# A change to a kernel

A Trainium2 kernel in Tile. Each change is traced through the code before it is run; then its result is given, and at the end why.

## The inputs

From the reference program:

~~~python
D_MODEL = 1024
BATCH = 1
SEQ = 1024
DEPTH = 1
DEC_BATCH = 8
DEC_SEQ = 4
PAST_LEN = 2048
PAGE_SIZE = 128
D_MIX = D_MODEL
D_CONV = D_MIX // 4
CONV_WIDTH = 31
H_HGRN = 4
DK_HGRN = 128
D_HGRN = D_MIX // 2
DV_HGRN = D_HGRN // H_HGRN
HGRN_CHUNK = 64
HEAD_DIM = 64
D_ATTN = D_MIX - D_CONV - D_HGRN
H_ATTN = D_ATTN // HEAD_DIM
KV_HEADS = 2
GROUP = H_ATTN // KV_HEADS
WINDOW = 128
ATTN_BLOCK = 128
NUM_BUCKETS = 32
MAX_DISTANCE = 128
D_FF = 4 * D_MODEL
N_MOD = 6
EPS = 1e-6
IN_SIZES = (D_CONV, D_CONV, H_HGRN * DK_HGRN, H_HGRN * DK_HGRN, D_HGRN, D_HGRN,
            D_ATTN, KV_HEADS * HEAD_DIM, KV_HEADS * HEAD_DIM)
IN_WIDTH = sum(IN_SIZES)
kernel_name = "hymba_conv_hgrn2_swa_adaln_step"
_drawn_inputs = setup_inputs
def setup_inputs(seed: int = 0) -> dict:
    key = jax.random.key(seed)
    ks = jax.random.split(key, 26)
    f32 = jnp.float32
    def nrm(k, shape, scale=1.0):
        return scale * jax.random.normal(k, shape, f32)
    w_buf = min(WINDOW, PAST_LEN)
    return {
        "x_prompt": nrm(ks[0], (BATCH, SEQ, D_MODEL)),
        "x_sample": nrm(ks[1], (DEC_BATCH, DEC_SEQ, D_MODEL)),
        "cache_conv": nrm(ks[2], (DEPTH, DEC_BATCH, CONV_WIDTH - 1, D_CONV), 0.5),
        "state_hgrn": nrm(ks[3], (DEPTH, DEC_BATCH, H_HGRN, DK_HGRN, DV_HGRN), 0.5),
        "cache_swa_k": nrm(ks[4], (DEPTH, DEC_BATCH, w_buf, KV_HEADS, HEAD_DIM)),
        "cache_swa_v": nrm(ks[5], (DEPTH, DEC_BATCH, w_buf, KV_HEADS, HEAD_DIM)),
        "c_prompt": nrm(ks[6], (BATCH, D_MODEL)),
        "c_sample": nrm(ks[7], (DEC_BATCH, D_MODEL)),
        "rel_bias": nrm(ks[8], (NUM_BUCKETS, H_ATTN), 0.5),
        "w_ada": nrm(ks[9], (DEPTH, D_MODEL, N_MOD * D_MODEL), 0.5 * D_MODEL ** -0.5),
        "b_ada": nrm(ks[10], (DEPTH, N_MOD * D_MODEL), 0.02),
        "norm_mix_g": 1 + nrm(ks[11], (DEPTH, D_MODEL), 0.05),
        "w_in": nrm(ks[12], (DEPTH, D_MODEL, IN_WIDTH), D_MODEL ** -0.5),
        "conv_w": nrm(ks[13], (DEPTH, CONV_WIDTH, D_CONV), CONV_WIDTH ** -0.5),
        "conv_b": nrm(ks[14], (DEPTH, D_CONV), 0.02),
        "conv_ln_g": 1 + nrm(ks[15], (DEPTH, D_CONV), 0.05),
        "conv_ln_b": nrm(ks[16], (DEPTH, D_CONV), 0.02),
        "hgrn_lb": nrm(ks[17], (DEPTH, H_HGRN * DK_HGRN), 0.5),
        "hgrn_norm_g": 1 + nrm(ks[18], (DEPTH, DV_HGRN), 0.05),
        "attn_sinks": nrm(ks[19], (DEPTH, H_ATTN), 0.5),
        "w_out": nrm(ks[20], (DEPTH, D_MIX, D_MODEL), D_MIX ** -0.5),
        "norm_mlp_g": 1 + nrm(ks[21], (DEPTH, D_MODEL), 0.05),
        "w_up": nrm(ks[22], (DEPTH, D_MODEL, D_FF), D_MODEL ** -0.5),
        "w_down": nrm(ks[23], (DEPTH, D_FF, D_MODEL), D_FF ** -0.5),
        "final_g": 1 + nrm(ks[24], (D_MODEL,), 0.05),
    }
def setup_inputs(seed=0):
    import zlib
    import numpy as np
    out = dict(_drawn_inputs(seed))
    spreads = {}
    factors = {'rel_bias': 16.349,
     'conv_b': 8.0,
     'conv_ln_g': 8.0,
     'conv_ln_b': 44.129,
     'hgrn_norm_g': 8.0,
     'attn_sinks': 64.0,
     'norm_mlp_g': 4.067}
    for name, (base, spread) in spreads.items():
        noise = np.random.default_rng([zlib.crc32(name.encode()), seed]).standard_normal(out[name].shape)
        drawn = base * np.exp(spread * noise) if base else spread * noise
        out[name] = __import__('jax').numpy.asarray(drawn.astype(out[name].dtype))
    for name, factor in factors.items():
        out[name] = (out[name] * factor).astype(out[name].dtype)
    return out
~~~

## The kernel

This version passes the check below. Parts that the changes do not touch are left out, as marked.

~~~python
from contextlib import ExitStack
import numpy as np
import concourse.bass as bass
import concourse.tile as tile
from concourse import mybir
from concourse.masks import make_identity
from concourse._compat import with_exitstack
F32 = mybir.dt.float32
F32R = mybir.dt.float32r
U8 = mybir.dt.uint8
AF = mybir.ActivationFunctionType
ALU = mybir.AluOpType
# ... lines 13 to 15 left out
P = 128
D = 1024
KD = D // P
NP = 1024
NB = 8
NI = 4
NS = NB * NI
T = NP + NS
CW = 352
NCH = T // CW
SP = NP - 2 * CW
FF = 4096
HT = T // 2
HC = HT // 2
SEQ = (2, 1, 6, 7, 4, 5, 3)
CONV = 31
EPS = 1e-6
NEG = -1e30
NC = 9
LW = 383
TZ = 32 * 384
@with_exitstack
def kernel_body(
# ... lines 39 to 45 stand in the diff
    cp = pool(ctx, name="cp", bufs=1)
    big = pool(ctx, name="big", bufs=1)
    rp = pool(ctx, name="rp", bufs=2)
    sm = pool(ctx, name="sm", bufs=2)
    dp = pool(ctx, name="dp", bufs=1, space=DRAM)
    wpool = pool(ctx, name="wpool", bufs=11)
    p1 = ExitStack()
    ps_o = pool(p1, name="ps_o", bufs=5, space=PSUM)
    ps_a = pool(p1, name="ps_a", bufs=1, space=PSUM)
    ps_g = pool(p1, name="ps_g", bufs=2, space=PSUM)
    hx = pool(p1, name="hx", bufs=1)
    hp = pool(p1, name="hp", bufs=7)
    vp = pool(p1, name="vp", bufs=1)
    load = nc.sync.dma_start
    store = nc.sync.dma_start
    mm = nc.tensor.matmul
    tr = nc.tensor.transpose
    stt = nc.vector.scalar_tensor_tensor
    ts = nc.vector.tensor_scalar
    tt = nc.vector.tensor_tensor
    vcopy = nc.vector.tensor_copy
    scopy = nc.scalar.copy
    act = nc.scalar.activation
    def psum(src, tag, shape):
        n = int(np.prod(shape[1:]))
        v = src.tile([P, 512], F32, tag=tag, name="ps" + tag)[: shape[0], :n]
        return v.rearrange("p (a b) -> p a b", b=shape[2]) if len(shape) == 3 else v
    pso = lambda shape: psum(ps_o, "o", shape)
    psg = lambda shape: psum(ps_g, "g", shape)
    pa_bank = ps_a.tile([P, 512], F32, name="pa_bank")
    def bc3(ap, n):
        return ap.unsqueeze(2).to_broadcast([ap.shape[0], ap.shape[1], n])
    def bcm(ap, n):
        return ap.unsqueeze(1).to_broadcast([ap.shape[0], n, ap.shape[1]])
    def v3(ap, b):
        return ap.rearrange("p (a b) -> p a b", b=b)
    def W(n=T, p=P):
        return wpool.tile([P, T], F32, tag="W", name="W")[:p, :n]
    def H(n=516, p=P):
        return hp.tile([P, 516], F32, tag="H", name="H")[:p, :n]
    def HR(n, p=P):
        return hp.tile([P, 516], F32R, tag="H", name="HR")[:p, :n]
    def S(n, p=P, tag=None):
        return sm.tile([P, n], F32, tag=tag or f"s{n}", name="s")[:p]
    cst = W(D, 9)
    load(cst[0:1, :], c_prompt)
    load(cst[1:9, :], c_sample)
    ident = cp.tile([P, P], F32, name="ident")
    make_identity(nc, ident)
    ones = cp.tile([P, P], F32, name="ones")
    nc.vector.memset(ones, 1.0)
    id32 = cp.tile([P, 32], F32, name="id32")
    for j in range(4):
        nc.vector.tensor_copy(id32[j * 32 : j * 32 + 32, :], ident[j * 32 : j * 32 + 32, j * 32 : j * 32 + 32])
    mhalf = cp.tile([P, 16], F32, name="mhalf")
    nc.vector.memset(mhalf, -0.5)
    big_m = big.tile([P, KD, T], F32, name="big_m")
    hh = hx.tile([P, KD, T], F32R, name="hh")
    hl = hx.tile([P, KD, T], F32R, name="hl")
    mod = cp.tile([P, 48, 9], F32, name="mod")
    s1 = cp.tile([P, KD, 9], F32, name="s1")
    s2 = cp.tile([P, KD, 9], F32, name="s2")
    xsp = dp.tile([P, KD, T], F32, name="xsp")
    def keep_clock(n):
        pw = pso([P, P])
        for _ in range(n):
            mm(pw, lhsT=ident, rhs=ident, start=True, stop=True)
    def rms_rstd(rstd, ss, inv):
        nc.gpsimd.tensor_scalar(out=rstd, in0=ss, scalar1=inv, scalar2=EPS, op0=ALU.mult, op1=ALU.add)
        nc.gpsimd.tensor_tensor(out=rstd, in0=rstd, in1=mhalf[: rstd.shape[0], : rstd.shape[1]], op=ALU.pow)
    def ring_load(parts, n):
        raw = rp.tile([P, D], F32, tag="wr", name="wr")
        for lo, hi, src in parts:
            load(v3(raw, n)[:, :, lo:hi], src)
        return raw
    def ring(parts, n, raw=None):
        raw = raw or ring_load(parts, n)
        wh = rp.tile([P, D], F32R, tag="wh", name="wh")
        wl = rp.tile([P, D], F32R, tag="wl", name="wl")
        scopy(wh, raw)
        tt(out=wl, in0=raw, in1=wh.bitcast(F32), op=ALU.subtract)
        return v3(wh, n), v3(wl, n)
    wcol = lambda w, n0, n1: w[0, :, n0:n1].rearrange("(k p) n -> p k n", p=P)
    def gemm(pt, wh, wl, order, rhs, c, first=True, last=True):
        for i, k in enumerate(order):
            a, b = rhs(k, c)
            mm(pt, lhsT=wh[:, k, :], rhs=a, start=(first and i == 0), stop=False)
            mm(pt, lhsT=wh[:, k, :], rhs=b, start=False, stop=False)
            mm(pt, lhsT=wl[:, k, :], rhs=a, start=False, stop=(last and i == len(order) - 1))
# ... lines 135 to 141 stand in the diff
    vec = lambda nm, i=0: vT[:, vo[nm] + i : vo[nm] + i + 1]
    nc.gpsimd.memset(cT, 0.0)
    pc = pso([P, KD, 9])
    for k in range(KD):
        tr(pc[:, k, :], cst[:, k * P : (k + 1) * P], ident[:9, :9])
    cth = v3(H(KD * 9), 9)
    act(cth, pc, AF.Tanh, scale=0.5)
    ts(out=cth, in0=cth, scalar1=0.5, scalar2=0.5, op0=ALU.mult, op1=ALU.add)
# ... lines 150 to 156 stand in the diff
    nc.vector.memset(tabl, 1.0)
    oneh = H(384, 33)
    masks = cp.tile([P, 5, 32], U8, name="masks")
    mraw = H(160)
    vo = {}
    def small_loads():
        load(fold, c_fold)
        load(brow, b_ada[0].rearrange("(a p) -> a p", p=P))
# ... lines 165 to 172 stand in the diff
        for ct in range(2):
            load(vrow[r : r + CONV, :], conv_w[0, :, ct * P : (ct + 1) * P])
            vo[f"cw{ct}"] = r
            r += CONV
            yield
        load(tabl[0:32, :], rel_bias)
        load(oneh, c_onehot)
        yield
        load(snk, sinks[0:1, :].to_broadcast([P, 4]))
        for h in range(4):
            load(snr[h * 32 : h * 32 + 32, :], sinks[0:1, h : h + 1].to_broadcast([32, 1]))
            yield
        load(mraw, c_mask.rearrange("p a b -> p (a b)"))
        yield
    hlg = lambda ct: half[:, ct : ct + 1]
    hlb = lambda ct: half[:, 2 + ct : 3 + ct]
    hhg = half[:, 4:5]
    def ada_early(p):
        st = {}
        def load_raw(q):
            st[q] = W(D).rearrange("p (b k n) -> p b k n", b=2, k=2)
            for i in range(2):
                c0 = i * D + p * 256
                load(st[q][:, i], w_ada[0, q * 256 : (q + 1) * 256, c0 : c0 + 256].rearrange("(k p) n -> p k n", p=P))
        def unit(q):
            pa, pm = pa_bank[:, 0:256], v3(pa_bank[:, 256:292], 18)
            if q < 4:
                if q not in st:
                    load_raw(q)
                for j in range(4):
                    mm(pa[j * 32 : j * 32 + 32, :], lhsT=cT[:, q * 2 + j % 2, :], rhs=st[q][:, j // 2, j % 2, :], start=(q == 0), stop=(q == 3))
                if q == 3:
                    st["m"] = H(256)
                    scopy(st["m"], pa)
            else:
                for i in range(2):
                    mm(pm[:, i, :], lhsT=st["m"][:, i * P : (i + 1) * P], rhs=fold, start=True, stop=True)
                for i in range(2):
                    b = slice(i * 8 + p * 2, i * 8 + p * 2 + 2)
                    tt(out=mod[:, b, :], in0=pm[:, :, i * 9 : i * 9 + 9], in1=bc3(bT[:, b], 9), op=ALU.add)
        return [lambda q=q: unit(q) for q in range(5)], [lambda q=q: load_raw(q) for q in range(4)]
    def ada_block(B):
        pa, pm = pa_bank[:, 0:256], v3(pa_bank[:, 256:512], P)
        st = {}
        def unit(k):
            raw = rp.tile([P, D], F32, tag="ar", name="ar", bufs=1) if k % 2 == 0 else vp.tile([P, D], F32, tag="ar2", name="ar2", bufs=1)
            load(raw, w_ada[0, k * P : (k + 1) * P, B * D : (B + 1) * D])
            for j in range(4):
                mm(pa[j * 32 : j * 32 + 32, :], lhsT=cT[:, k, :], rhs=raw[:, j * 256 : (j + 1) * 256], start=(k == 0), stop=(k == KD - 1))
            if k == KD - 1:
                st["m"] = H(256)
                scopy(st["m"], pa)
        def last():
            for i in range(2):
                tr(pm[:, i, :], st["m"][:, i * P : (i + 1) * P], ident)
            for i in range(2):
                b = slice(B * 8 + i, B * 8 + 8, 2)
                tt(out=mod[:, b, :], in0=v3(pm[:, i, :], 32)[:, :, 0:9], in1=bc3(bT[:, b], 9), op=ALU.add)
        return [lambda k=k: (unit(k), unit(k + 1)) for k in range(0, KD, 2)] + [last]
    xts, dgs = {}, {}
    conv_s = [vp.tile([P, NB, 34], F32, name=f"as{ct}") for ct in range(2)]
    VT = lambda: vp.tile([P, T], F32, tag="V", name="V", bufs=3)
    def x_load(t):
        n = P if t < 8 else NS
        xts[t] = VT()[:n, :D] if t < 3 else W(D, n)
        load(xts[t], x_prompt[0, t * P : (t + 1) * P, :] if t < 8 else x_sample.rearrange("b i d -> (b i) d"))
    def x_tile(t):
        n = P if t < 8 else NS
        xt = xts[t]
        ss, rs = S(1, n, "xss"), S(1, n, "xrs")
        act(hh[:n, t % 2 * 4 : t % 2 * 4 + 4, 2 * CW : 2 * CW + 256], v3(xt, 256), AF.Square, accum_out=ss)
        rms_rstd(rs, ss, 1.0 / D)
        dgs[t] = conv_s[t % 4 // 2].rearrange("p a b -> p (a b)")[:n, t % 2 * P : t % 2 * P + n]
        nc.gpsimd.tensor_scalar(out=dgs[t], in0=ident[:n, :n], scalar1=rs, scalar2=None, op0=ALU.mult)
        for g in range(2):
            px = pso([P, 4, n])
            for k in range(4):
                kk = g * 4 + k
                tr(px[:, k, :], xt[:, kk * P : (kk + 1) * P], ident[:n, :n])
            (scopy if g == 0 and t % 2 else vcopy)(big_m[:, g * 4 : g * 4 + 4, t * P : t * P + n], px)
    def rstd_bc(c):
        pb = pso([P, CW])
        lo, hi = c * CW, (c + 1) * CW
        for t in range(NC):
            a, b = max(lo, t * P), min(hi, t * P + P)
            if a < b:
                dg = dgs[t]
                mm(pb[:, a - lo : b - lo], lhsT=ones[: dg.shape[0], :], rhs=dg[:, a - t * P : b - t * P], start=True, stop=True)
        return pb
    def mod_sample(sv, pb, s, sh, ks, eng=None):
# ... lines 263 to 265 left out
        b4 = lambda v: v[:, ks, 1:9].unsqueeze(3).to_broadcast([P, sv.shape[1], NB, NI])
# ... lines 267 to 272 left out
    def modulate(c, pb, s, sh, tmp, sv, k0=0, k1=KD, xh={}, eng=None):
# ... lines 274 to 278 left out
        for k in range(k0, k1 + 1):
# ... lines 280 to 294 left out
            if k > k0:
                v, hi, lo = v0[k - 1][:, :n], hh[:, k - 1, a].bitcast(F32), hl[:, k - 1, a]
# ... lines 297 to 306 left out
        stt(out=s1[:, a, :], in0=mod[:, 8 + 2 * i : 10 + 2 * i, :], scalar=1.0,
            in1=bc3(vT[:, vo["nmix"] + 2 * i : vo["nmix"] + 2 * i + 2], 9), op0=ALU.add, op1=ALU.mult)
# ... lines 309 to 325 left out
    def proj_units(parts, evac, key=None):
# ... lines 327 to 333 left out
        src = [(lo, hi, wcol(w_in, n0, n0 + hi - lo)) for lo, hi, n0 in parts]
# ... lines 335 to 338 left out
        def quarters(c):
            pt = (psg if c == 0 else pso)([P, CW])
# ... lines 341 to 346 left out
    def lazy(f):
        box = []
        def get():
            if not box:
                box.append(f())
            return box[0]
# ... lines 353 to 434 left out
        while not all(k in done for k in keys):
# ... lines 436 to 454 left out
        for _ in range(30):
# ... lines 456 to 467 left out
        ts(out=pr, in0=ap[:, 0:NP], scalar1=w(0), scalar2=vec("cb", ct), op0=ALU.mult, op1=ALU.add)
        ts(out=sa, in0=asm[:, :, 0:NI], scalar1=w(0), scalar2=vec("cb", ct), op0=ALU.mult, op1=ALU.add)
# ... lines 470 to 487 left out
    def s_conv_ln():
        yield from need("taps0", "taps1")
        for t in range(NC):
# ... lines 491 to 495 left out
            st, ag, rs = S(6, n, "bst"), S(2, n, "bag"), S(1, n, "brs")
# ... lines 497 to 502 left out
            pb = pso([P, 2, n])
# ... lines 504 to 527 left out
    def s_hgrn(h):
# ... lines 529 to 543 left out
        tt(out=Q[:, :NP], in0=Q[:, :NP], in1=f[:, :NP], op=ALU.mult)
# ... lines 545 to 608 left out
        for g in range(2):
            po = pso([P, 4, P])
            ss, rs = S(4, P, "oss"), S(4, P, "ors")
# ... lines 612 to 626 left out
        for g in range(2):
            pt = pso([P, 4 * P])
# ... lines 629 to 637 left out
    def s_hgrn_sample(p):
# ... lines 639 to 651 left out
        tt(out=As, in0=lev(), in1=bcm(ident[:NS, :NS], 2), op=ALU.mult)
        tt(out=q_, in0=q_, in1=f_, op=ALU.mult)
# ... lines 654 to 670 left out
        tt(out=kx[:, :, 1, :], in0=k_, in1=kh.bitcast(F32), op=ALU.subtract)
# ... lines 672 to 713 left out
        pt = pso([NS, 2, P])
        for i in range(2):
            mm(pt[:, i, :], lhsT=id32, rhs=osb[:, i, :], start=True, stop=True)
        ss, rs = S(2, NS, "pss"), S(2, NS, "prs")
# ... lines 718 to 721 left out
        tt(out=ob, in0=pt, in1=bc3(rs, P), op=ALU.mult)
# ... lines 723 to 733 left out
    def s_attn():
# ... lines 735 to 753 left out
        def soft(c, kv, psc):
# ... lines 755 to 760 left out
            nm, den = S(2, P, "nm"), S(2, P, "den")
# ... lines 762 to 807 left out
    def s_attn_sample():
# ... lines 809 to 824 left out
        tt(out=v3(ssc[:, :NP], P), in0=bcm(bs[:, 0:128], NB), in1=bc3(bmk, P), op=ALU.add)
        tt(out=v3(ssc[:, NP:T], NI), in0=bcm(bs[:, 128:132], NB), in1=bc3(bmk, NI), op=ALU.add)
# ... lines 827 to 845 left out
        nm, dn, ex, rc = (S(1, P, t) for t in ("snm", "sdn", "sex", "src"))
        nc.vector.reduce_max(out=nm, in_=ssc, axis=AX.X)
        ts(out=nm, in0=nm, scalar1=snr, scalar2=-1.0, op0=ALU.max, op1=ALU.mult)
        act(ssc, ssc, AF.Exp, bias=nm, accum_out=dn)
        act(ex, snr, AF.Exp, bias=nm)
        tt(out=dn, in0=dn, in1=ex, op=ALU.add)
        nc.vector.reciprocal(rc, dn)
        ts(out=ssc, in0=ssc, scalar1=rc, scalar2=None, op0=ALU.mult)
        yield
        osm = qsm
        for g in range(3):
# ... lines 857 to 866 left out
            scopy(pT[:w], pp[:w])
            yield
            pos = pso([P, 2, NS])
            for h in range(4):
                kv, pr = h // 2, h % 2
                d = slice(kv * 64, kv * 64 + 64)
                for i in range(n):
                    l = vc[:, i, d] if g < 2 else vas[:, d]
                    mm(pos[pr * 64 : pr * 64 + 64, kv, :], lhsT=l, rhs=pT[:w, i, h * 32 : h * 32 + 32],
# ... lines 876 to 882 left out
        scopy(big_m[:, 6:8, NP:T], osm)
# ... lines 884 to 886 left out
    with order:
        smalls = small_loads()
        rb = W()
        ada_e, ada_r = [], []
        for p in range(4):
            a, b = ada_early(p)
            ada_e.append(a)
            ada_r.append(b)
        xh = {}
        parts = [u[NCH + 1](c) for c in range(NCH) for u in u_cg]
        def small_step(n):
            for _ in range(n):
                next(smalls, None)
        def vec_step(dst, src, n):
            pv = pso([P, n])
            tr(pv, src, ident[:n, :n])
            scopy(dst, pv)
        def rb_step(c):
            scopy(rb[:, c * CW : (c + 1) * CW], rstd_bc(c))
        def xh_step(c):
            a = slice(c * CW, (c + 1) * CW)
            for k in range(3):
                if c == 0:
                    xh[k] = VT()
                tt(out=xh[k][:, a], in0=big_m[:, k, a], in1=rb[:, a], op=ALU.mult)
# ... lines 912 to 915 left out
        def mod_step(p, c):
            modulate(c, rb[:, c * CW : (c + 1) * CW], s1, 0, lambda: H(CW),
                     v3(H(2 * NS), NS) if c == NCH - 1 else None, 2 * p, 2 * p + 2, xh, nc.gpsimd)
# ... lines 919 to 935 left out
        vec_step(bT, brow, 48)
        x_load(5)
        small_step(2)
        x_load(6)
        small_step(2)
        u_cg[1][NCH + 2]()
        small_step(4)
        small_step(2)
        x_load(7)
        x_tile(0)
        x_tile(1)
        x_tile(2)
# ... lines 948 to 954 stand in the diff
        ada_step(0, 3)
        ada_step(0, 4)
        keep_clock(2)
        x_tile(3)
        ada_step(1, 0)
        u_cg[1][NCH]()
        mod_step(0, 0)
        next(parts[1], None)
        x_tile(4)
        x_tile(5)
        rb_step(1)
        next(parts[0], None)
# ... lines 967 to 1020 left out
        last_load = store(xsp[:, 4, :], big_m[:, 4, :])
    ctx.enter_context(tc.issue_after(last_load.ins))
    vcopy(masks, v3(mraw, 32))
    for k in (5, 0, 1, 6, 7, 2, 3):
        store(xsp[:, k, :], big_m[:, k, :])
    ts(out=half, in0=vT[:, vo["lg"] : vo["lg"] + 5], scalar1=0.5, scalar2=None, op0=ALU.mult)
    lb6 = cp.tile([P, 6, 4], F32, name="lb6")
    lbt, lbe, lbA, lbB, lbC, lbN = (lb6[:, i, :] for i in range(6))
    raw_lb = vT[:, vo["hlb"] : vo["hlb"] + 4]
    tt(out=lbt, in0=raw_lb, in1=raw_lb, op=ALU.subtract)
    act(lbe, lbt, AF.Exp)
    nc.vector.reciprocal(lbt, lbe)
    tt(out=lbe, in0=lbe, in1=lbt, op=ALU.mult)
    tt(out=lbt, in0=lbe, in1=lbe, op=ALU.subtract)
    ts(out=lbB, in0=lbt, scalar1=-0.5, scalar2=0.5, op0=ALU.mult, op1=ALU.add)
    tt(out=lbA, in0=lbt, in1=lbB, op=ALU.add)
    ts(out=lbC, in0=lbA, scalar1=-1.0, scalar2=1.0, op0=ALU.mult, op1=ALU.add)
    ts(out=lbN, in0=lbB, scalar1=-1.0, scalar2=None, op0=ALU.mult)
# ... lines 1039 to 1046 left out
    for B in range(2, 6):
        u = ada_block(B)
        ada_l.append(u[0] if prev is None else lambda f=prev, g=u[0]: (f(), g()))
        ada_l += u[1:-1]
        prev = u[-1]
    ada_l.append(prev)
    slots = list(range(3, len(dense) - 4))
    at = {}
    for i, u in enumerate(ada_l):
        at.setdefault(slots[int((i + 0.5) * len(slots) / len(ada_l))], []).append(u)
    plan = []
    for i, d in enumerate(dense):
        plan.append(d)
        plan += [(ada_w, u) for u in at.get(i, [])]
# ... lines 1061 to 1064 left out
    streams.append([s_values(), 0.5, 0.0])
# ... lines 1066 to 1077 left out
    env = {}
    ROLE = {2: "B", 1: "A", 6: "A", 7: "E", 4: "D", 5: "C", 3: "B"}
    BLOCK = {"A": (0, 0), "B": (1, 0), "C": (0, 1), "D": (1, 1)}
    UNITS = [(p, j) for p in SEQ for j in range(4)]
    def events(*pairs):
        ev = {}
        for key, us in pairs:
            for i, u in enumerate(us):
                ev.setdefault(u, []).append(key + (i,))
# ... lines 1087 to 1089 left out
    MID = (("S",), (0, 1, 3, 5)), (("L", 6), (1, 2, 4, 6)), (("M",), range(6, 10)), (("L", 7), range(7, 11)), (("X",), range(10, 14))
    EV_DOWN = events(*HEAD, *MID, *LATE, (("L", 3), range(20, 24)))
    EV_LAST = events(*HEAD, *MID, *LATE, (("L", 3), (17, 18, 19, 20)))
    EV_UP = events((("S",), (3, 4, 5, 6)), (("L", 6), (4, 5, 6, 7)), (("M",), (7, 7, 7, 8)), (("L", 7), (8, 8, 8, 9)),
                   (("X",), range(10, 14)), *LATE, (("L", 3), range(20, 24)))
    EV_READ = events(*[(("R", p), range(4 * a - 4, 4 * a)) for a, p in enumerate(SEQ)])
    def hv(buf, n, th):
        return buf[:, n, th * HT : (th + 1) * HT]
    def two(ap):
        return ap.rearrange("p (c w) -> p c w", c=2)
    def tmp():
        return env["nt"].tile([P, HT], F32, tag="t", name="t")
    class Phase:
        def __init__(self, w, row0, col0, ev, src=None, keep=False, a_at=(2, 4)):
            self.w, self.row0, self.col0, self.ev = w, row0, col0, ev
            self.src, self.keep, self.a_at = src, keep, a_at
            self.slots, self.raw, self.wu, self.tt, self.s = {}, {}, {}, {}, {}
        def slots_from(self, q):
            self.slots = {"B": q.slots["A"], "A": q.slots["E"], "C": q.slots["D"], "D": q.slots["C"], "E": q.slots["B"]}
        def w_load(self, role):
            kh, nh = BLOCK[role]
            for ch in range(2):
                t = v3(self.slots[role][ch], 256)
                c0 = self.col0 + nh * 512 + ch * 256
                r0 = self.row0 + kh * 512
                load(t, self.w[0, r0 : r0 + 512, c0 : c0 + 256].rearrange("(k p) n -> p k n", p=P))
                self.raw[role, ch] = t
        def w_sum(self, role, ch):
            if role == "E":
                self.raw["E", ch] = v3(self.slots["E"][ch], 256)
            r = {x: self.raw.get((x, ch)) for x in "ABCDE"}
            if role == "C":
                tt(out=r["C"], in0=r["C"], in1=r["D"], op=ALU.add)
            else:
                x = {"A": "C", "E": "D", "B": "B"}[role]
                tt(out=r[role], in0=r[x], in1=r["A"], op=ALU.subtract)
        def w_cast(self, u):
            p, j = UNITS[u]
            raw = self.raw[ROLE[p], j // 2][:, :, j % 2 * P : j % 2 * P + P]
            t = rp.tile([P, D], F32R, tag=("wh", "wl")[u % 2], name="wu").rearrange("p (s k n) -> p s k n", s=2, k=4)
            scopy(t[:, 0], raw)
            self.wu[p, j] = t, raw
        def w_lo(self, u):
            t, raw = self.wu[UNITS[u]]
            tt(out=t[:, 1], in0=raw, in1=t[:, 0].bitcast(F32), op=ALU.subtract)
        def rows(self, i):
            return [hv(self.src, kh * 4 + i, th) for kh in range(2) for th in range(2)]
        def sums(self, e):
            if e[0] not in "SM":
                return
            b11, b12, b21, b22 = self.rows(e[-1])
            if e[0] == "S":
                tt(out=b11, in0=b12, in1=b11, op=ALU.subtract)
                s = self.s[e[-1]] = tmp()
                tt(out=s, in0=b22, in1=b11, op=ALU.subtract)
            if e[0] == "M":
                tt(out=b12, in0=b22, in1=b12, op=ALU.subtract)
        def t_cast(self, e):
# ... lines 1148 to 1150 left out
            t = self.tt[p, i] = wpool.tile([P, 2, HT], F32R, tag="W", name="tu")
            if e[0] == "R":
                load(t.bitcast(F32), thd[p][i])
                return
            b11, b12, b21, b22 = self.rows(i)
            s = {2: b21, 1: b11, 6: self.s.get(i), 7: b12, 4: b21, 5: b11, 3: b22}[p]
            scopy(t[:, 0], s)
            self.s[p, i] = s
        def t_lo(self, e):
            if e[0] == "L":
# ... lines 1161 to 1163 left out
                if self.keep:
                    store(thd[p][i], t.bitcast(F32))
# ... lines 1166 to 1168 left out
        def part(self, out, p, j, i, lo, hi, fresh):
            w, t = self.wu[p, j][0], self.tt[p, i][:, :, lo:hi]
            mm(out, lhsT=w[:, 0, i], rhs=t[:, 0], start=fresh and i == 0, stop=False, skip_group_check=not fresh)
            mm(out, lhsT=w[:, 0, i], rhs=t[:, 1], start=False, stop=False, skip_group_check=not fresh)
            mm(out, lhsT=w[:, 1, i], rhs=t[:, 0], start=False, stop=i == 3, skip_group_check=not fresh)
        def product(self, ps, p, j, fresh):
            for c in range(2):
                for i in range(4):
                    self.part(ps[:, c * 512 : c * 512 + HC], p, j, i, c * HC, (c + 1) * HC, fresh)
        def product_rows(self, ps, p):
            for i in range(4):
                for j in range(4):
                    for c in range(2):
                        self.part(ps[j][:, c * 512 : c * 512 + HC], p, j, i, c * HC, (c + 1) * HC, False)
    thd = {p: [dp.tile([P, 2, HT], F32, name=f"th{p}{i}") for i in range(4)] for p in SEQ}
    def bank2():
        n = env["n"] = env.get("n", -1) + 1
        return env["ppA" if n % 4 < 2 else "ppB"].tile([P, 1024], F32, tag="pp", name="pp")
    def pv(ps):
        return v3(ps, 512)[:, :, :HC]
    pending = []
    def flush():
        for f in pending:
            f()
        pending.clear()
    def step(ph, nxt, u, at=lambda u, place: None, wide=False):
        q, v = (ph, u + 3) if u + 3 < 28 else (nxt, u + 3 - 28)
        if q is not None and (UNITS[v]) not in q.wu:
            q.w_cast(v)
        else:
            q = None
        evs = [(ph, e) for e in ph.ev.get(u, ())] + [(nxt, e) for e in (nxt.ev.get(u - 28, ()) if nxt else ())]
        for x, e in evs:
            x.t_cast(e)
        if not wide:
            flush()
        at(u, 1)
        if q is not None:
            q.w_lo(v)
        for x, e in evs:
            x.t_lo(e)
        for x, e in evs:
            x.sums(e)
        if wide:
            flush()
        for ch in range(2):
            for x, role, when in ((ph, "A", ph.a_at[ch]), (ph, "E", 8 + 2 * ch), (ph, "B", 13 + 2 * ch), (nxt, "C", 23 + ch)):
                if x is not None and u == when:
                    x.w_sum(role, ch)
        at(u, 2)
        if nxt is not None:
            for when, role in ((13, "A"), (16, "B"), (18, "C"), (21, "D")):
                if u == when:
                    nxt.w_load(role)
    def flow(ph, nxt, update, tail=None, rows=(), at=lambda u, place: None):
        ps = {}
        if nxt is not None:
            nxt.slots_from(ph)
        for u, (p, j) in enumerate(UNITS):
            if tail is not None and u == 20:
                tail(ph)
                return
            if p in (2, 1, 5):
                ps[j] = bank2()
            if p not in rows:
                ph.product(ps[j], p, j, p in (2, 1, 5))
            at(u, -1)
            if p in rows and j == 0:
                ph.w_cast(u + 3)
                ph.w_lo(u + 3)
                flush()
                ph.product_rows(ps, p)
            step(ph, nxt, u, at, p in rows)
            pending.append(lambda p=p, j=j, t=ps[j]: update(p, j, t))
# ... lines 1243 to 1247 left out
    def out_cast(i):
        raw = out_raw[out_seq[i][1]]
        wh = rp.tile([P, D], F32R, tag="wh", name="wh")
        wl = rp.tile([P, D], F32R, tag="wl", name="wl")
        scopy(wh, raw)
        out_w[i] = wh, wl, raw
    def out_lo(i):
        wh, wl, raw = out_w[i]
        tt(out=wl, in0=raw, in1=wh.bitcast(F32), op=ALU.subtract)
    def split_cast(th, k):
        t = wpool.tile([P, 2, HT], F32R, tag="W", name="tu") if th == 0 else ot.tile([P, 2, HT], F32R, name=f"ot{k}")
# ... lines 1259 to 1262 left out
        tt(out=t[:, 1], in0=hv(big_m, k, th), in1=t[:, 0].bitcast(F32), op=ALU.subtract)
    def out_product(i, ps):
        th = out_seq[i][0]
        wh, wl = (v3(x, P) for x in out_w[i][:2])
# ... lines 1267 to 1306 left out
    xr = xb.tile([P, KD, T], F32, name="xr")
# ... lines 1308 to 1315 left out
    ys = ysp.tile([P, KD, NS], F32, name="ys")
    nrm = rp.tile([P, D], F32, tag="ar", name="nrm", bufs=1)
# ... lines 1318 to 1324 left out
    stt(out=s2, in0=mod[:, 32:40, :], scalar=1.0, in1=bc3(vT[:, vo["nmlp"] : vo["nmlp"] + 8], 9), op0=ALU.add, op1=ALU.mult)
    x1d = dp.tile([P, KD, T], F32, name="x1d")
    WHERE = {2: (0, 0), 1: (0, 0), 6: (0, 1), 7: (1, 1), 4: (1, 0), 5: (1, 1), 3: (0, 1)}
    NPH = NP - HT
    s_ps = lambda ps: ps[:, 512 + NPH - HC : 512 + HC]
    def add_to(buf, p, j, ps, opened=False):
# ... lines 1331 to 1336 left out
    def gate(n, th, ps, g0):
        v = two(hv(xr, n, th))
        stt(out=v, in0=pv(ps), scalar=mod[:, g0 + n, 0:1], in1=v, op0=ALU.mult, op1=ALU.add)
    def bi(v):
        return v.rearrange("p k (b i) -> p k b i", i=NI)
    def b4(v):
        return v[:, :, 1:9].unsqueeze(3).to_broadcast([P, KD, NB, NI])
# ... lines 1344 to 1357 left out
    QB = HT // 6
    norm = {}
    def norm_sum(th):
        ps = norm["ps"] = bank2()
# ... lines 1362 to 1364 left out
    def norm_rstd():
        ss, rs = S(6, QB, "nss"), S(6, QB, "nrs")
# ... lines 1367 to 1369 left out
    def norm_diag():
        dg = v3(nrm[:QB, :HT], QB)
        tt(out=dg, in0=bcm(ident[:QB, :QB], 6), in1=bc3(norm["rs"], QB), op=ALU.mult)
        norm["dg"] = nrm[:QB, :HT]
    def norm_bc():
        ps, dg = norm["ps"], norm["dg"]
# ... lines 1376 to 1389 left out
    up.slots = {"B": w2[6:8], "A": w2[0:2], "C": w2[2:4], "D": wr, "E": w2[4:6]}
# ... lines 1391 to 1393 left out
    for i, (th, n) in enumerate(out_seq):
        ps = bank2()
# ... lines 1396 to 1403 left out
        flush()
# ... lines 1405 to 1420 left out
        for e in LEAD.get(i, ()):
            up.t_cast(e)
        for e in LEAD.get(i, ()):
# ... lines 1424 to 1430 left out
        for when, role in ((4, "B"), (9, "D"), (11, "A"), (12, "C")):
            if i == when:
                up.w_load(role)
        pending.append(lambda th=th, n=n, ps=ps: out_gate(th, n, ps))
        if i == 1:
            behind.close()
    def at_up0(u, place):
        if place == -1:
            if u == 0:
                flush()
                up.w_cast(2)
                tt(out=bi(ys), in0=bi(ys), in1=b4(mod[:, 16:24, :]), op=ALU.mult)
                tt(out=xr[:, :, NP:T], in0=ys, in1=xs, op=ALU.add)
                act(ys, xr[:, :, NP:T], AF.Square)
                out_acc(1, 7)
                nc.vector.tensor_reduce(out=acc[1][:, NPH:HT], in_=ys.rearrange("p k s -> p s k"), axis=AX.X, op=ALU.add)
                norm_sum(1)
                up.w_lo(2)
                for n in range(KD):
                    store(hv(x1d, n, 1), hv(xr, n, 1))
# ... lines 1451 to 1455 left out
        if place == 1:
            if u == 0:
                norm_rstd()
                tt(out=bi(xs), in0=bi(xr[:, :, NP:T]), in1=b4(s2), op=ALU.mult)
            if u == 2:
                sv = big_m[:, :, NP:T]
                tt(out=sv, in0=xs, in1=bcm(norm["rb"][:, NPH:HT], KD), op=ALU.mult)
                tt(out=bi(sv), in0=bi(sv), in1=b4(mod[:, 24:32, :]), op=ALU.add)
                norm_mod(1, 0, 4)
            if u == 3:
                norm_mod(1, 1, 5)
        if place == 2:
            if u in (3, 4):
                norm_mod(1, u - 1, u + 3)
    p2.close()
    hb = pool(ctx, name="hbp", bufs=1).tile([P, KD, T], F32, name="hb")
    ubuf = [hb, big_m] * 2
    dns = [Phase(w_down, g * D, 0, EV_DOWN if g + 1 < G8 else EV_LAST, src=ubuf[g]) for g in range(G8)]
    def relu2(v):
        act(v, v, AF.Relu)
        act(v, v, AF.Square)
    def up_update(ub):
        def f(p, j, ps):
            nh, th = WHERE[p]
            v = hv(ub, nh * 4 + j, th)
            if p == 4:
                act(two(v), pv(ps), AF.Relu)
                act(v, v, AF.Square)
                return
            add_to(ub, p, j, ps, opened=True)
            if p in (1, 5, 3):
                relu2(v)
        return f
    G2 = 40
    ysum = cT
    def at_up3(u, place):
        if place != 2:
            return
        if u == 0:
            for k in range(KD):
                load(hb[:, k, :], x1d[:, k, :])
        if u == 5:
            tt(out=bi(ys), in0=bi(xr[:, :, NP:T]), in1=b4(mod[:, G2 : G2 + 8, :]), op=ALU.mult)
            tt(out=ys, in0=ys, in1=hb[:, :, NP:T], op=ALU.add)
        if 6 <= u < 22:
            n, th = (u - 6) // 2, u % 2
            w = width(th)
            v = hv(xr, n, th)[:, :w]
            stt(out=v, in0=v, scalar=mod[:, G2 + n, 0:1], in1=hv(hb, n, th)[:, :w], op0=ALU.mult, op1=ALU.add)
    def last_update(p, j, ps):
        nh, th = WHERE[p]
# ... lines 1507 to 1596 stand in the diff
    n = np.maximum(n, 0)
    nf = np.maximum(n, 16).astype(np.float32)
    large = 16 + (np.log(nf / np.float32(16)) / np.float32(np.log(8.0)) * np.float32(16)).astype(np.int32)
    return np.where(n < 16, n, np.minimum(large, 31))
def _constants():
    s = np.arange(P)[:, None]
    s = s % 32
    t = np.arange(32)[None, :]
    mask = np.zeros((P, 5, 32), np.float32)
    for i in range(5):
        mask[:, i, :] = (((s >> i) ^ 1) == (t >> i)) & (((t >> i) & 1) == 1)
    onehot = np.zeros((33, 384), np.float32)
    for j in range(384):
        rel = 255 - j
        if 0 <= rel <= 128:
            onehot[int(_bucket(np.array(rel))), j] = 1.0
        else:
            onehot[32, j] = NEG
    row, col = np.arange(P)[:, None], np.arange(18)[None]
    fold = ((row % 32 == col % 9) & (row // 64 == col // 9)).astype(np.float32)
    rows = (np.arange(P) % 32) // 4
    bmask = np.where(rows[:, None] == np.arange(NB)[None], 0.0, NEG).astype(np.float32)
    bdiag = (np.arange(3 * NS)[:, None] % NS // NI == np.arange(NB)[None]).astype(np.float32)
    return dict(c_mask=mask, c_onehot=onehot, c_fold=fold, c_bmask=bmask, c_bdiag=bdiag,
                c_rep=np.tile(np.eye(4, dtype=np.float32), (1, 8)))
_INS = ["x_prompt", "x_sample", "cache_conv", "state_hgrn", "cache_swa_k", "cache_swa_v", "c_prompt", "c_sample",
# ... lines 1623 to 1629 stand in the diff
    from concourse.bass_utils import run_bass_kernel_spmd as _run
    nc = _bacc.Bacc("TRN2", target_bir_lowering=False, num_devices=1, dynamic_dma_scratch_size=2048)
    arrays, args = {}, []
    every = dict(inputs, **_constants())
    for name in _INS:
        a = np.ascontiguousarray(every[name])
        arrays[f"in_{name}_dram"] = a
        args.append(nc.dram_tensor(f"in_{name}_dram", a.shape, mybir.dt.from_np(a.dtype), kind="ExternalInput").ap())
    for i, shape in enumerate(_OUTS):
        args.append(nc.dram_tensor(f"out_{i}_dram", shape, F32, kind="ExternalOutput").ap())
# ... lines 1640 to 1643 stand in the diff
~~~

## The check

Each version is built for the chip and then run in the instruction-level simulator with its race detector on. The run must end, and the outputs must be finite and agree with the reference within bounds. A version can fail by a data race, a semaphore race, a deadlock, NaN or inf, wrong values, a read of memory that it has not written, or a refusal by the build. The simulator fills memory that was never written with NaN and refuses most reads of bytes that still belong to an earlier tile. Tile gives a tile its slot at its first write; tiles of one tag take their slots in the order in which the code first writes them, while other ready work may be reordered; a deadlock over slots is found when the kernel is built.

## Change 1, to the kernel above

~~~diff
--- before.py
+++ after.py
@@ -39,7 +39,7 @@
     ctx, tc, x_prompt, x_sample, cache_conv, state_hgrn, cache_k, cache_v, c_prompt, c_sample, rel_bias,
     w_ada, b_ada, norm_mix_g, w_in, conv_w, conv_b, conv_ln_g, conv_ln_b, hgrn_lb, hgrn_norm_g, sinks,
     w_out, norm_mlp_g, w_up, w_down, final_g, c_mask, c_onehot, c_fold, c_bmask, c_bdiag, c_rep,
-    y_prompt, y_sample, o_conv_p, o_conv_s, o_hg_p, o_hg_s, o_k_p, o_k_s, o_v_p, o_v_s,
+    y_t, o_conv_p, o_conv_s, o_hg_p, o_hg_s, o_k_p, o_k_s, o_v_p, o_v_s,
 ):
     nc = tc.nc
     pool = lambda st, **k: st.enter_context(tc.tile_pool(**k))
@@ -135,7 +135,7 @@
         return pt
     def hrhs(k, c):
         return hh[:, k, c * CW : (c + 1) * CW], hl[:, k, c * CW : (c + 1) * CW]
-    vT = cp.tile([P, 89], F32, name="vT")
+    vT = cp.tile([P, 97], F32, name="vT")
     bT = cp.tile([P, 48], F32, name="bT")
     cT = cp.tile([P, KD, 32], F32, name="cT")
     half = cp.tile([P, 5], F32, name="half")
@@ -150,7 +150,7 @@
     tt(out=cT[:, :, 0:9], in0=cth, in1=pc, op=ALU.mult)
     fold = cp.tile([P, 18], F32, name="fold")
     brow = H(P, 48)
-    vrow = H(P, 89)
+    vrow = H(P, 97)
     snk = cp.tile([P, 4], F32, name="snk")
     snr = cp.tile([P, 1], F32, name="snr")
     tabl = cp.tile([33, 4], F32, name="tabl")
@@ -165,8 +165,8 @@
         yield
         r = 0
         for nm, src, n in (("nmix", norm_mix_g, 8), ("nmlp", norm_mlp_g, 8), ("cb", conv_b, 2), ("lg", conv_ln_g, 2),
-                           ("lb", conv_ln_b, 2), ("hg", hgrn_norm_g, 1), ("hlb", hgrn_lb, 4)):
-            load(vrow[r : r + n, :], src[0].rearrange("(a p) -> a p", p=P))
+                           ("lb", conv_ln_b, 2), ("hg", hgrn_norm_g, 1), ("hlb", hgrn_lb, 4), ("fg", final_g, 8)):
+            load(vrow[r : r + n, :], (src if nm == "fg" else src[0]).rearrange("(a p) -> a p", p=P))
             vo[nm] = r
             r += n
             yield
@@ -948,7 +948,7 @@
         rb_step(0)
         xh_step(0)
         u_cg[0][NCH]()
-        vec_step(vT, vrow, 89)
+        vec_step(vT, vrow, 97)
         ada_step(0, 0)
         ada_step(0, 1)
         ada_step(0, 2)
@@ -1507,90 +1507,128 @@
         gate(nh * 4 + j, th, ps, G2)
         if p in (6, 7):
             scopy(ysum[:, nh * 4 + j, :], s_ps(ps))
-    def turn(t, pt):
-        n = P if t < 8 else NS
-        for k in range(KD):
-            tr(pt[:n, k * P : (k + 1) * P], xr[:, k, t * P : t * P + P] if t < 8 else ys[:, k, :], ident)
-    def final_sum(t, pt):
-        n = P if t < 8 else NS
-        yo = env["yo"].pop(0)[:n]
-        ss, rs = S(1, n, "fs1"), S(1, n, "frs")
-        act(yo, pt[:n], AF.Square, accum_out=ss)
-        rms_rstd(rs, ss, 1.0 / D)
-        return t, pt[:n], yo, rs
-    def final_out(t, pt, yo, rs):
-        if t < 4:
-            act(yo, pt, AF.Copy, scale=rs)
-            nc.gpsimd.tensor_tensor(out=yo, in0=yo, in1=env["fg"], op=ALU.mult)
-        else:
-            stt(out=yo, in0=pt, scalar=rs, in1=env["fg"][: yo.shape[0]], op0=ALU.mult, op1=ALU.mult)
-        store(y_prompt[0, t * P : (t + 1) * P, :] if t < 8 else y_sample.rearrange("b i d -> (b i) d"), yo)
+    fg = lambda n: vT[:, vo["fg"] + n : vo["fg"] + n + 1]
+    y_v = y_t.rearrange("(k p) t -> p k t", p=P)
+    def z_square(n):
+        act(hb[:, n, :HT], xr[:, n, :HT], AF.Square)
+        if n:
+            tt(out=hb[:, 0, :HT], in0=hb[:, 0, :HT], in1=hb[:, n, :HT], op=ALU.add)
+    def at_dn3(u, place):
+        if place != 2:
+            return
+        if 9 <= u <= 12:
+            z_square(u - 9)
+        if u == 17:
+            tt(out=bi(ysum), in0=bi(ysum), in1=b4(mod[:, G2 : G2 + 8, :]), op=ALU.mult)
+            tt(out=ys, in0=ys, in1=ysum, op=ALU.add)
+        if u in (18, 19):
+            z_square(u - 14)
+    def f_sum(srcs, view):
+        for b in range(view.shape[1]):
+            for i, s in enumerate(srcs):
+                mm(view[:, b, :], lhsT=s[:, b * QB : (b + 1) * QB], rhs=ones[:, 0:2], start=i == 0, stop=i == len(srcs) - 1)
+    def f_rstd(view):
+        m = view.shape[1]
+        ss, rs = S(6, QB, "nss")[:, :m], S(6, QB, "nrs")[:, :m]
+        ts(out=ss, in0=view[:, :, 0], scalar1=1.0 / D, scalar2=EPS, op0=ALU.mult, op1=ALU.add)
+        nc.gpsimd.tensor_tensor(out=rs, in0=ss, in1=mhalf[:QB, :m], op=ALU.pow)
+        return rs
+    def f_diag(rs, o):
+        m = rs.shape[1]
+        dg = nrm[:QB, o : o + m * QB]
+        tt(out=v3(dg, QB), in0=bcm(ident[:QB, :QB], m), in1=bc3(rs, QB), op=ALU.mult)
+        return dg
+    def f_bc(dst, dg):
+        mm(dst, lhsT=ones[:QB, :], rhs=dg, start=True, stop=True)
+    def f_out(n, lo, rb):
+        v = xr[:, n, lo : lo + HC]
+        stt(out=v, in0=v, scalar=fg(n), in1=rb, op0=ALU.mult, op1=ALU.mult)
+    def f_store(n0, n1, lo, hi, src=xr):
+        store(y_v[:, n0:n1, lo:hi], src[:, n0:n1, lo:hi])
     def last_tail(ph):
-        env["yo"] = [ph.slots[r][c] for r in "AEDCA" for c in range(2)]
-        fin = []
-        def both(j, ps):
-            for n in (4 + j, j):
-                gate(n, 1, ps, G2)
-            v = ysum.rearrange("p (h j) s -> p h j s", h=2)[:, :, j]
-            tt(out=v, in0=s_ps(ps).unsqueeze(1).to_broadcast([P, 2, NS]), in1=v, op=ALU.add)
-        for j in range(4):
-            ps = bank2()
-            ph.product(ps, 5, j, True)
-            step(ph, None, 20 + j)
-            pt = bank2()
-            turn(j, pt)
-            fin.append(final_sum(j, pt))
-            if j:
-                final_out(*fin[j - 1])
-            pending.append(lambda j=j, ps=ps: both(j, ps))
-        cut = 5 * P - HT
-        pa = [bank2() for _ in range(2)]
-        def first(j, ps):
-            v = xr[:, j, 5 * P : NP]
-            stt(out=v, in0=ps[:, : NP - 5 * P], scalar=mod[:, G2 + j, 0:1], in1=v, op0=ALU.mult, op1=ALU.add)
-            tt(out=ysum[:, j, :], in0=ps[:, NP - 5 * P :], in1=ysum[:, j, :], op=ALU.add)
-        def second(j, ps):
-            v = xr[:, j, HT : 5 * P]
-            stt(out=v, in0=ps, scalar=mod[:, G2 + j, 0:1], in1=v, op0=ALU.mult, op1=ALU.add)
-        for j in range(4):
-            ps = pa[j // 2][:, j % 2 * 512 : j % 2 * 512 + HT - cut]
+        ps, rs, dg = {}, {}, {}
+        at = lambda c: HT + c * HC
+        def update(c, p, j):
+            n = j + 4 if p == 5 else j
+            lo, w = at(c), HC - c * NS
+            v = xr[:, n, lo : lo + w]
+            stt(out=v, in0=ps[j][:, c * 512 : c * 512 + w], scalar=mod[:, G2 + n, 0:1], in1=v, op0=ALU.mult, op1=ALU.add)
+            if c:
+                t = S(NS, P, "yt")
+                tt(out=v3(t, NI), in0=v3(s_ps(ps[j]), NI), in1=bc3(mod[:, G2 + n, 1:9], NI), op=ALU.mult)
+                tt(out=xr[:, n, NP:T], in0=t, in1=ys[:, n, :], op=ALU.add)
+            act(hb[:, n, lo : lo + HC], xr[:, n, lo : lo + HC], AF.Square)
+            if n != 4 and (c, n) != (1, 3):
+                a = hb[:, 4, lo : lo + HC]
+                nc.gpsimd.tensor_tensor(out=a, in0=a, in1=hb[:, n, lo : lo + HC], op=ALU.add)
+        rb = lambda g: {"z0": ps[2][:, 512 : 512 + HC], "z1": ps[3][:, 512 : 512 + HC], "a": ps[1][:, :HC], "b": ps[3][:, :HC]}[g]
+        view = lambda t, o, m: v3(t[:QB, o + 300 : o + 300 + 2 * m], 2)
+        outs_z = {4: (4, 0), 5: (5, 0), 6: (6, 0), 7: (7, 0), 8: (4, 1), 9: (5, 1)}
+        outs_a = {11: (0,), 12: (1, 2), 13: (3,), 14: (4,)}
+        def beside(m):
+            if m == 0:
+                z_square(6)
+                z_square(7)
+            if m == 2:
+                f_sum([hb[:, 0, :HT]], view(ps[0], 512, 6))
+                rs["z"] = f_rstd(view(ps[0], 512, 6))
+            if m == 3:
+                dg["z"] = f_diag(rs["z"], 0)
+                rz = env["rz"] = tmp()
+                for c in range(2):
+                    f_bc(rb(f"z{c}"), dg["z"][:, c * HC : (c + 1) * HC])
+                for c in range(2):
+                    scopy(rz[:, c * HC : (c + 1) * HC], rb(f"z{c}"))
+                for n in range(4):
+                    act(hb[:, n, :HT], xr[:, n, :HT], AF.Copy, scale=fg(n))
+                    nc.gpsimd.tensor_tensor(out=hb[:, n, :HT], in0=hb[:, n, :HT], in1=rz, op=ALU.mult)
+                    if n % 2:
+                        f_store(n - 1, n + 1, 0, HT, hb)
+            if 4 <= m < 8:
+                f_out(m, 0, rb("z0"))
+            if 6 <= m < 10:
+                f_out(m - 2, HC, rb("z1"))
+                if m % 2:
+                    f_store(m - 3, m - 1, 0, HT)
+            if m == 9:
+                f_sum([hb[:, 4, at(0) : at(1)]], view(ps[0], 0, 3))
+                rs["a"] = f_rstd(view(ps[0], 0, 3))
+            if m == 10:
+                dg["a"] = f_diag(rs["a"], HT)
+                f_bc(rb("a"), dg["a"])
+            for n in outs_a.get(m, ()):
+                f_out(n, at(0), rb("a"))
+                if n in (1, 3):
+                    f_store(n - 1, n + 1, at(0), at(1))
+        for m, (c, p, j) in enumerate((c, p, j) for c in range(2) for p in (5, 3) for j in range(4)):
+            if (c, p) == (0, 5):
+                ps[j] = bank2()
             for i in range(4):
-                ph.part(ps, 3, j, i, cut, HT, True)
-            if j == 0:
-                step(ph, None, 24)
-                final_out(*fin[3])
-            flush()
-            pending.append(lambda j=j, ps=ps: first(j, ps))
-        pt = {t: bank2() for t in (5, 6)}
-        pb = bank2()
-        pt.update({t: bank2() for t in (7, 8, 4)})
-        fin = []
-        for j in range(4):
-            ps = pb[:, j * cut : (j + 1) * cut]
-            for i in range(4):
-                ph.part(ps, 3, j, i, 0, cut, True)
-            flush()
-            if j == 0:
-                tt(out=bi(ysum), in0=bi(ysum), in1=b4(mod[:, G2 : G2 + 8, :]), op=ALU.mult)
-                tt(out=ys, in0=ys, in1=ysum, op=ALU.add)
-            turn(5 + j, pt[5 + j])
-            fin.append(final_sum(5 + j, pt[5 + j]))
-            if j:
-                final_out(*fin[j - 1])
-            pending.append(lambda j=j, ps=ps: second(j, ps))
+                ph.part(ps[j][:, c * 512 : c * 512 + HC], p, j, i, c * HC, (c + 1) * HC, p == 5)
+            if m < 5:
+                step(ph, None, 20 + m)
+            else:
+                flush()
+            pending.append(lambda c=c, p=p, j=j: update(c, p, j))
+            beside(m)
         flush()
-        turn(4, pt[4])
-        fin.append(final_sum(4, pt[4]))
-        for f in fin[3:]:
-            final_out(*f)
+        f_sum([hb[:, n, at(1) : T] for n in (4, 3)], view(ps[2], 0, 3))
+        rs["b"] = f_rstd(view(ps[2], 0, 3))
+        for n in (5, 6, 7):
+            f_out(n, at(0), rb("a"))
+        f_store(4, 8, at(0), at(1))
+        dg["b"] = f_diag(rs["b"], 0)
+        f_bc(rb("b"), dg["b"])
+        for n in range(KD):
+            f_out(n, at(1), rb("b"))
+            if n % 2:
+                f_store(n - 1, n + 1, at(1), T)
     for g in range(G8):
         nxt = ups[g + 1] if g + 1 < G8 else None
         flow(ups[g], dns[g], up_update(ubuf[g]), rows=(6,) if g == 0 else (),
              **({0: dict(at=at_up0), G8 - 1: dict(at=at_up3)}.get(g, {})))
         if g == G8 - 1:
-            env["fg"] = rp.tile([P, D], F32, tag="ar", name="fg", bufs=1)
-            load(env["fg"], final_g.rearrange("(o d) -> o d", o=1).to_broadcast([P, D]))
-            flow(dns[g], None, last_update, tail=last_tail)
+            flow(dns[g], None, last_update, tail=last_tail, at=at_dn3)
         else:
             flow(dns[g], nxt, lambda p, j, ps, o=g == 0: add_to(xr, p, j, ps, opened=o))
 def _bucket(n):
@@ -1623,7 +1661,7 @@
         "rel_bias", "w_ada", "b_ada", "norm_mix_g", "w_in", "conv_w", "conv_b", "conv_ln_g", "conv_ln_b", "hgrn_lb",
         "hgrn_norm_g", "attn_sinks", "w_out", "norm_mlp_g", "w_up", "w_down", "final_g",
         "c_mask", "c_onehot", "c_fold", "c_bmask", "c_bdiag", "c_rep"]
-_OUTS = [(1, 1024, 1024), (8, 4, 1024), (1, 1, 30, 256), (1, 8, 30, 256), (1, 1, 4, 128, 128), (1, 8, 4, 128, 128),
+_OUTS = [(D, T), (1, 1, 30, 256), (1, 8, 30, 256), (1, 1, 4, 128, 128), (1, 8, 4, 128, 128),
          (1, 1, 128, 2, 64), (1, 8, 128, 2, 64), (1, 1, 128, 2, 64), (1, 8, 128, 2, 64)]
 def kernel(**inputs):
     import concourse.bacc as _bacc
@@ -1640,4 +1678,6 @@
     with tile.TileContext(nc, schedule_with_timeline_sim=True) as tc:
         kernel_body(tc, *args)
     r = _run(nc, [arrays], core_ids=[0])
-    return tuple(r.results[0][f"out_{i}_dram"] for i in range(len(_OUTS)))
+    y, *rest = (r.results[0][f"out_{i}_dram"] for i in range(len(_OUTS)))
+    y = np.ascontiguousarray(y.T)
+    return (y[:NP].reshape(1, NP, D), y[NP:].reshape(NB, NI, D), *rest)
~~~

### Trace

1. The diff in order.
 - The signature and `_OUTS` merge y into `y_t` of shape (1024, 1056).
 - `vT` and `vrow` widen from 89 to 97, with a new entry "fg" and one more `yield` in `small_loads`. `vec_step(vT, vrow, 97)` follows.
 - `turn`, `final_sum` and `final_out` go, and with them the "fg" tile of tag "ar". `z_square`, `at_dn3` and the `f_*` helpers come in over `hb`, `xr`, `nrm`, `ones`, and sm tags "nss" and "nrs".
 - `last_tail` is rewritten over four `bank2()` tiles (8 banks). `flow` gets `at=at_dn3`, and the host transposes the result.

2. Rows of `vrow`. The counts are 8+8+2+2+2+1+4 = 27, then 8 for "fg" makes 35, and two taps of 31 make 97, the new width. `final_g` has shape (1024,), and the code takes `src` whole for it, so it becomes [8, 128]. `vec_step` transposes [128, 97] to [97, 128] only if read the other way: `tr(pv, src, ident[:n,:n])` with src of n=97 partitions gives [128, 97]. It matches.

3. Does the extra `yield` starve a load? `vrow` is complete after call 1+8+2 = 11 of the generator. The printed calls after `vec_step(bT, brow, 48)` are 2+2+4+2 = 10, and `brow` needed at least one call before it, so at least 11 precede `vec_step(vT...)`. The tail of the generator (`mraw`) now needs call 17 instead of 16. The remaining `small_step` calls are in lines left out, so this stays a residual doubt.

4. Geometry. HT=528, HC=264, QB=88, NPH=496. `s_ps` is columns 744:776, 32 wide. Update c=0 writes xr 528:792. Update c=1 has w=232 and writes 792:1024, and samples 1024:1056 come from `t + ys`. In `t`, `v3(t, 4)` is [128,8,4] and `bc3(mod[...1:9], 4)` is [128,8,4]. The shapes agree, and only one operand is in PSUM.

5. Is the algebra kept? The old tail added product 5 to n=4+j and n=j, and product 3 to n=j. The new one reads the bank after p=5 into n=j+4, then accumulates p=3 (start False) and reads into n=j, giving P5+P3. Samples: `ysum` holds the p=6 and p=7 values by u=16, since the u=15 update is flushed then. At u=17 they are gated and added to `ys`. Updates c=1 add the rest to `ys` once per n. The sums are the same.

6. Are the first-half squares late enough? n=0..3 in th=0 finish with p=1 (u=7, flushed at u=8); `z_square(0)` is at u=9. n=4 (u=16) is flushed at 17 and squared at 18; n=5 is flushed at 18 and squared at 19. n=6 and 7 are flushed by 19 and by `step(ph, None, 20)`, and squared in `beside(0)`, which comes after the step. `hb` was last read by `at_up3` (u up to 21 of the up phase), and `dns[3]` has source `big_m`. All are ordered by tile dependencies.

7. PSUM bits. The Trainium skill's PSUM page says `first_mm` clears the bits of the whole 2 KiB bank over the quadrants written, so each helper matmul with start=True must not sit in a bank between p=5 and p=3.
 - z sum: ps[0] bank 1 columns 812:824 at m=2; that bank opens for c=1 at m=8.
 - z0, z1: ps[2] and ps[3] bank 1 at m=3; they open at m=10 and 11. z0 is read through m=7, z1 through m=9.
 - a sum: ps[0] bank 0 at m=9; closed at m=4, and read by the flush at m=5.
 - a broadcast: ps[1] bank 0 at m=10, closed at m=5 and read at m=6.
 - b sum: ps[2] bank 0, and b broadcast: ps[3] bank 0, after everything.
 None lies inside an open group. Columns 300:306 also miss 0:264. Engine-against-engine use of a bank is ordered by Tile.

8. Weight tiles. `w_cast` takes tag "wh" or "wl" by u%2, from `rp` with bufs=2: four slots. The loop is c outer, p, j inner, so wu[5,0] (u=20) is read at m=0 and again at m=8, while wu[3,0] (u=24, same tag "wh") is needed at m=4. Is this a slot cycle? u=24's first write waits for the m=8 matmuls. Those write ps[0] bank 1, whose only earlier users are the z sum and `f_rstd`; they need `tt[5,i]` and wu[5,0], both present. Nothing in m=8 reads a result of m=4. m=9 writes ps[1] bank 1, untouched before.

9. Following the same chain: m=6 waits on u=26, which waits on u=22, released by m=10. m=10 writes ps[2] bank 1 after `scopy(rz...)` and `f_out(4..7, 0, z0)`. These touch xr columns 0:264 of n=4..7, last written by the p=4 gates, not by any p=3 update (columns from 528). m=7 waits on m=11, which waits on the z1 reads, equally free of p=3. m=12..15 need only the (3,j) tiles. The graph including slot edges has no cycle, and a scheduler that takes other ready work can place m=8..11 ahead. It rests on range-exact tracking of `xr`, so it is the tightest point.

10. PSUM slots: four new `bank2()` at m=0..3 replace the p=1 group. Its last update (u=19) is flushed at m=0, before ps[3] is needed at m=3. This closes.

11. `hb` sums for th=1: n=4 comes first in each c, then the others are added; (1,3) is skipped and supplied as a second source by `for n in (4, 3)`. `nrm` slices 0:528, 528:792 and 0:264 fit 1024. The diagonal places rs[i,b] at column b*88+i, matching the `f_sum` blocks.

12. Stores: th=0 n=0..3 from `hb` (scaled by fg, times rz), and n=4..7 from `xr` at m=7 and 9 after both halves. For a: stores 0:2, 2:4 and then 4:8 after n=5..7, with n=4 done at m=14. For b: pairs over 792:1056. Every element of `y_t` is written once. GpSimd operands are all SBUF; `f_out` reads one PSUM input.

13. Space: `yt` is 2×128 bytes, `vT` adds 32, and "fs1"/"frs" disappear. The growth is small.

14. Forecast. The riskiest new access is the c=1 reread of the p=5 weights through four slots. The independence of m=8..11 from the p=3 products (ps bank 1, xr columns below 528) closes it. Left over are the unprinted `small_step` count and that scheduling reliance. A pass is the likelier result, with a build-time slot deadlock the main alternative.

Verdict before the run: it passes the check (chance of passing: 63 in 100).

### Result

The version deadlocked.

~~~text
DeadlockException: Deadlock detected!
Tile wu_14096 (needed by I-14097, InstTensorCopy from kernel.py::1130) is waiting for a slot of tag 'wh' of pool 'rp' (bufs=2); all of that tag's slots are held by wu_13975, wu_14047.
If the tiles on a line above must be live at the same time, raise bufs= for their tag or give some of them another tag.
  line 1678, in kernel: with tile.TileContext(nc, schedule_with_timeline_sim=True) as tc:
~~~

## Trying a fix

The build finds no slot of tag 'wh' for wu_14096. Its writer, an InstTensorCopy, is the `scopy(t[:, 0], raw)` of `w_cast`; the holders wu_13975 and wu_14047 are the tiles of u=20 and u=22, and wu_14096 is that of u=24, cast by `step` at m=1. The new loop runs p=5, p=3, then both again for c=1, so u=20 and u=22 stay live until m=8 and m=10, while m=4 needs u=24 from those two slots. Steps 8 and 9 relied on m=8 to m=11 being placed ahead, which the build did not manage. Odd units have the same slip in 'wl'. A repair must end each weight tile's life within its pass. Casting again for c=1 from `raw`, which nothing overwrites in `last_tail`, needs no space and keeps the column order.

~~~diff
--- before.py
+++ after.py
@@ -1609,5 +1609,9 @@
                 step(ph, None, 20 + m)
             else:
+                if m < 13:
+                    ph.w_cast(15 + m)
                 flush()
+                if m < 13:
+                    ph.w_lo(15 + m)
             pending.append(lambda c=c, p=p, j=j: update(c, p, j))
             beside(m)
~~~

`step` casts units 23 to 27 at m=0 to 4, and the patch casts 20 to 27 again at m=5 to 12, always three products ahead. The two slots of each tag then turn as in `flow`: the new tile of u=20 waits only for m=4. Space does not grow. The raw blocks of roles C and B must survive to m=12, and no load follows in this phase. What remains is the unprinted count of `small_step` calls and any fault in the new sums that the deadlock hid. Chance of passing: 80 in 100.

The patched version passed the check.

The run confirms that casting the eight weight tiles again removes the deadlock and that the raw blocks last until then; it was simulated, not run on a chip. The patch cures the fault and keeps the column order. It gives up the single cast: eight more copies and eight more subtractions. "A repair must end each weight tile's life within its pass" is too strong: more slots would also do, space permitting.

## Why change 1 failed

The rule is the one in the message: a first write waits while live tiles hold all of its tag's slots. A tile is live until its last reader, wherever the code puts that reader. Before the change `ph.product(ps, 5, j, True)` ran both halves of a p=5 product in one turn, so those tiles gave their slots back in code order. The p=3 tiles were read in two passes there too, but they are only four, two of each tag, and so they fit. No printed line puts the m=8 matmuls ahead of m=4, and which edge kept them back is not named.

On a chip. The build stops while the instructions are being ordered, so no program exists and nothing reaches a chip.

The trace in hindsight. Steps 8 and 9 went wrong. Step 8 saw the second read at m=8 and the need at m=4, and asked "Is this a slot cycle?". It then closed on the m=8 matmuls needing only `tt[5,i]` and wu[5,0], "both present". Step 9 let a scheduler "place m=8..11 ahead". That it would do so was assumed, although ready work merely may be reordered.

The printed counts showed the danger: eight weight tiles, u=20 to 27, whose lives all overlap in code order, against `bufs=2` for each of two tags. Step 14 repeated the error: it said that the independence of m=8..11 from the p=3 products "closes it", but independence does not make the scheduler issue them early. It named a slot deadlock as the main alternative but ranked it below a pass. Its other doubt, the unprinted `small_step` count, did no harm: the patched version leaves those calls alone and passed.

Step 5 also misplaced a write: the sample sums go to `xr[:, n, NP:T]` with `ys` as an input, not into `ys`. Each n is still written once.

To carry over. When a loop is reordered so that tiles are read in a second pass, count the tiles of each tag live together in code order against `bufs`. Do not close an excess by supposing that the scheduler will hoist the later readers.
